# A change to a kernel

A Trainium2 kernel in Tile. Each change is traced through the code before it is run; then its result is given, and at the end why.

## The inputs

From the reference program:

~~~python
D_MODEL = 1024
BATCH = 1
SEQ = 1024
DEPTH = 1
DEC_BATCH = 8
DEC_SEQ = 1
PAST_LEN = 4096
PAGE_SIZE = 128
H_A = 4
DH_A = 64
DV_A = 2 * DH_A
D_A = H_A * DV_A
H_B = 8
P_B = 64
D_B = H_B * P_B
G_B = 2
N_B = 128
CONV_B = D_B + 2 * G_B * N_B
H_C = 4
DK_C = 128
DV_C = 128
D_C = H_C * DV_C
CONV_C = 2 * H_C * DK_C + D_C
CONV_W = 4
D_MIX = D_A + D_B + D_C
IN_SPLITS = (2 * H_A * DH_A, 2 * H_A * DH_A, D_A, CONV_B, H_B, CONV_C, H_C, H_C, D_MIX)
N_IN = sum(IN_SPLITS)
REL_BUCKETS = 32
REL_MAX_DIST = 128
Q_BLOCK = 128
CHUNK = 64
EPS = 1e-6
POOL_NUM = 5
POOL_DEN = 4
kernel_name = 'hybrid_diffattn_ssd_gdn_decoder_step'
~~~

## The kernel

This version passes the check below. Parts that the changes do not touch are left out, as marked.

~~~python
import math
from contextlib import ExitStack, contextmanager
import concourse.bass as bass
import concourse.tile as tile
from concourse import bass_isa, mybir
from concourse.masks import make_identity
from concourse._compat import with_exitstack
F32 = mybir.dt.float32
F32R = mybir.dt.float32r
BF16 = mybir.dt.bfloat16
I32 = mybir.dt.int32
AF = mybir.ActivationFunctionType
ALU = mybir.AluOpType
AX = mybir.AxisListType
PSUM = bass.MemoryType.PSUM
DRAM = bass.MemoryType.DRAM
P = 128
D = 1024
T = 1024
NT = T // P
NS = 8
NTOK = T + NS
CH = 344
NPG = 32
# ... lines 25 to 38 stand in the diff
NL = 4
E_CMB = "v"
E_EM = "gv"
E_HT = "g"
E_O = "s"
E_WO = "v"
E_SX = "gv"
E_SA = "v"
E_SY = "gv"
E_VD = "g"
# ... lines 49 to 54 left out
WB = 3
# ... lines 56 to 69 left out
EPS = 1e-6
NEG = -1.0e30
LAM_INIT = 0.8 - 0.6 * math.exp(0.0)
CQ, CK, CV, CX, CDT, CG, CB, CA, CZ = 0, 512, 1024, 1536, 2560, 2568, 4104, 4108, 4112
# ... lines 74 to 79 left out
def bl(ap, n):
    return ap.unsqueeze(len(ap.shape)).broadcast_to(list(ap.shape) + [n])
def bm(ap, n):
    return ap.unsqueeze(1).broadcast_to([ap.shape[0], n] + list(ap.shape[1:]))
# ... lines 84 to 92 left out
):
    nc = tc.nc
    V, S, G, TE, SP = nc.vector, nc.scalar, nc.gpsimd, nc.tensor, nc.sync
    const = ctx.enter_context(tc.tile_pool(name="const", bufs=1))
    up = ctx.enter_context(tc.tile_pool(name="up", bufs=NU))
    hp = ctx.enter_context(tc.tile_pool(name="hp", bufs=NH))
    sp = ctx.enter_context(tc.tile_pool(name="sp", bufs=2))
    kvp = ctx.enter_context(tc.tile_pool(name="kvp", bufs=2))
# ... lines 101 to 109 left out
    dr = ctx.enter_context(tc.tile_pool(name="dr", bufs=1, space=DRAM))
    top = ExitStack()
    hx = top.enter_context(tc.tile_pool(name="hx", bufs=16))
    wp = top.enter_context(tc.tile_pool(name="wp", bufs=4))
    LD, ST = SP, SP
# ... lines 115 to 122 left out
    def nm(s):
        uid[0] += 1
        return f"{s}_{uid[0]}"
    def unit(shape, dt=F32, n="u"):
        return up.tile(shape, dt, tag="u", name=nm(n))
    def half(shape=(P, 512), dt=F32, n="h"):
        return hp.tile(list(shape), dt, tag="h", name=nm(n))
    RING = {}
    rings = ["pm"]
    def bank(ring=None):
        r = ring or rings[-1]
        return PS[r].tile([P, 512], F32, tag="b", name=nm("b"))
    def small(shape, n, dt=F32, bufs=2):
        return sp.tile(shape, dt, tag=n, name=nm(n), bufs=bufs)
    def act(out, in_, func, bias=0.0, scale=1.0, accum=None):
        if accum is None:
            return S.activation(out, in_, func, bias=bias, scale=scale)
        return S.activation(out, in_, func, bias=bias, scale=scale, accum_out=accum)
    def tt(out, a, b, op):
        return V.tensor_tensor(out=out, in0=a, in1=b, op=op)
    EN = {"v": V, "g": G}
# ... lines 144 to 146 left out
        return V.scalar_tensor_tensor(out=out, in0=a, scalar=s, in1=b, op0=op0, op1=op1)
    def rsqrt(out, ms, n):
        p = out.shape[0]
        t = small([P, 16], "rsq")[0:p, 0:n]
        act(t, ms, AF.Ln)
        act(out, t, AF.Exp, scale=-0.5)
        tt(t, out, out, ALU.mult)
        tt(t, t, ms, ALU.mult)
        V.tensor_scalar(out=t, in0=t, scalar1=-0.5, scalar2=1.5, op0=ALU.mult, op1=ALU.add)
        tt(out, out, t, ALU.mult)
    def exp_ln_tables(after=None):
        if after is None:
# ... lines 159 to 162 left out
    def w_load(c0, queue=S):
        r = []
        for k0 in (0, 4):
            w32 = wp.tile([P, 4, P], F32, tag="w32", name=nm("w32"), bufs=2)
            queue.dma_start(out=w32, in_=w_in[0, k0 * P:(k0 + 4) * P, c0:c0 + P].rearrange("(k p) c -> p k c", p=P))
            r.append(w32)
        return r
    def w_split(w32, into=None):
        hi, lo = into or w_tiles()
        act(hi, w32, AF.Copy)
        G.tensor_tensor(out=lo, in0=w32, in1=hi.bitcast(F32), op=ALU.subtract)
        return [(hi[:, k], lo[:, k]) for k in range(4)]
    def w_split2(raw, into=None):
        r = []
        for i, w32 in enumerate(raw):
            r += w_split(w32, into and [t[:, 4 * i:4 * i + 4] for t in into])
        return r
    def w_tiles():
        hi = wp.tile([P, 4, P], F32R, tag="whi", name=nm("whi"), bufs=WB)
        lo = wp.tile([P, 4, P], F32R, tag="wlo", name=nm("wlo"), bufs=WB)
        return hi, lo
    raw = w_load(CQ, SP)
    c9 = unit([P, D], n="c9")
# ... lines 186 to 190 left out
    def x_load(t):
        xt = unit([P, D], n="xt")
        SP.dma_start(out=xt[0:P if t < NT else NS],
                     in_=x_prompt[0, t * P:(t + 1) * P, :] if t < NT else x_sample.rearrange("b l d -> (b l) d"))
        xs_t.append(xt)
# ... lines 196 to 202 left out
    ones = const.tile([P, P], F32, name="ones")
    G.memset(ones, 1.0)
    triu = const.tile([P, P], F32, name="triu")
    G.memset(triu, 1.0)
    G.affine_select(out=triu, in_=triu, pattern=[[1, P]], compare_op=ALU.is_ge, fill=0.0,
                    base=0, channel_multiplier=-1)
    mk = half([P, 2, 2, P], n="mk")
    G.memset(mk, 0.0)
    for c in range(2):
        for kd in range(2):
            G.affine_select(out=mk[:, c, kd], in_=mk[:, c, kd], pattern=[[1, P]], compare_op=ALU.is_ge,
# ... lines 214 to 225 left out
    SP.dma_start(out=vrow[105:109], in_=ssm_norm_g[0].rearrange("(t p) -> t p", p=P))
    SP.dma_start(out=vrow[109:110], in_=gdn_norm_g)
    for t in range(4, NT + 1):
        x_load(t)
    if LEAD > 3:
        lead_w.append(w_split2(w_load(CQ + P, SP), [kvp.tile([P, 8, P], F32R, tag="kt", name=nm("wk"), bufs=KB) for _ in range(2)]))
    pst = bank()
    TE.transpose(pst[:, 0:NV], vrow[0:NV, :], ident[0:NV, 0:NV])
    vec = const.tile([P, NV], F32, name="vec")
# ... lines 235 to 242 stand in the diff
    zfd = dr.tile([12, P, T], F32, name="zfd")
    gd = dr.tile([9, D], F32, name="gd")
    qd = dr.tile([NS, 512], F32, name="qd")
    bcd = dr.tile([NS, 2, 2, P], F32, name="bcd")
    invd = dr.tile([3, 4, 4, 8, 32, 32], F32, name="invd")
    relw = dr.tile([4, P, 384], F32, name="relw")
    def drive(*streams):
        st = [[g, float(total), 0.0] for g, total in streams]
        while st:
            s = min(st, key=lambda e: e[2] / e[1])
            try:
                rings.append(RING.get(s[0], rings[-1]))
                with boost(OFF.get(s[0], 0)):
                    s[2] += next(s[0])
            except StopIteration:
                st.remove(s)
# ... lines 259 to 273 left out
    G.memset(cT, 0.0)
# ... lines 275 to 278 left out
    G.memset(ss, 1.0)
    rst = const.tile([P, 9], F32, name="rst")
    def ada_load(q, tile):
        was = []
        for k0 in range(0, 8, 2):
# ... lines 284 to 287 left out
            was.append(wa)
        return was
    def ada_mod(q, was):
        ps = bank()
# ... lines 292 to 297 left out
        pt = bank()
        TE.transpose(pt[:, 0:P], modS, ident)
        ks = slice(2 * q, 2 * q + 2)
        tt(modT[:, :, ks], pt[:, 0:P].rearrange("p (s i r) -> p s i r", s=2, r=32)[:, :, :, 0:9],
           bl(vec[:, 0:16].rearrange("p (s k) -> p s k", s=2)[:, :, ks], 9), ALU.add)
        V.tensor_scalar_add(scT[:, ks], scT[:, ks], 1.0)
    junk = unit([P, 2, D], BF16, n="junk")
    def x_square(t):
        r = P if t < NT else NS
        if t % 2:
            V.tensor_tensor_reduce(out=junk[0:r, 1], in0=xs_t[t][0:r], in1=xs_t[t][0:r], scale=1.0, scalar=0.0,
                                   op0=ALU.mult, op1=ALU.add, accum_out=ss[0:r, t:t + 1])
        else:
            act(junk[0:r, 0], xs_t[t][0:r], AF.Square, accum=ss[0:r, t:t + 1])
    def x_norm(a, b):
        V.tensor_scalar(out=ss[:, a:b], in0=ss[:, a:b], scalar1=1.0 / D, scalar2=EPS, op0=ALU.mult, op1=ALU.add)
# ... lines 314 to 317 left out
    def hx_tile():
        return hx.tile([P, NTOK], F32, tag="hx", name=nm("hx"))
    xT = [hx_tile() for _ in range(7)]
    xT.append(unit([P, NTOK], n="xT"))
    adas = [ada_load(q, hx_tile if q < 2 else lambda: unit([P, D], n="wa")) for q in range(2)]
    xsT = half([P, 8, NS], n="xsT")
    for hf in range(2):
        for t in range(4 * hf, 4 * hf + 4 + hf):
            x_square(t)
        x_norm(4 * hf, 4 * hf + 4 + hf)
        for k in range(8):
            pst = bank()
            for i in range(4):
                TE.transpose(pst[:, i * P:(i + 1) * P], xs_t[4 * hf + i][:, k * P:(k + 1) * P], ident)
            sl = slice(hf * 512, hf * 512 + 512)
            if k % 2:
                S.copy(xT[k][:, sl], pst)
# ... lines 335 to 340 left out
    adas += [ada_load(q, lambda: unit([P, D], n="wa")) for q in range(2, 4)]
    hh, hl = [], []
    def h_make(q):
        ada_mod(q, adas[q])
        adas[q] = None
        ks = slice(2 * q, 2 * q + 2)
        hs = half([P, 2, NS], n="hs")
        tt(hs, xsT[:, ks], scT[:, ks, 1:9], ALU.mult)
        tt(hs, hs, shT[:, ks, 1:9], ALU.add)
        for k in range(2 * q, 2 * q + 2):
            x = xT[k]
            h, l = (hx.tile([P, NTOK], F32R, tag="hx", name=nm("hh")) for _ in range(2))
            V.tensor_copy(x[:, T:NTOK], hs[:, k % 2])
            for sl in (slice(0, 512), slice(512, T)):
                V.tensor_scalar(out=x[:, sl], in0=x[:, sl], scalar1=scT[:, k, 0:1], scalar2=shT[:, k, 0:1], op0=ALU.mult, op1=ALU.add)
            for sl in (slice(0, CH), slice(CH, 2 * CH), slice(2 * CH, NTOK)):
                S.copy(h[:, sl], x[:, sl])
                G.tensor_tensor(out=l[:, sl], in0=x[:, sl], in1=h[:, sl].bitcast(F32), op=ALU.subtract)
            xT[k] = None
            hh.append(h)
            hl.append(l)
    def proj_fm(items, ws, extra=0):
        def cols(n, halo):
            h0 = halo if n else 0
            N = CH + h0 + (h0 & 1)
            return N, h0, slice((n + 1) * CH - N, (n + 1) * CH)
        ps = [bank("pj" if i < 2 else "pm") for i in range(LEAD)]
        for k in range(8):
            for i in range(LEAD):
                N, h0, sl = cols(i % 3, items[i // 3][2])
                hi, lo = ws[i // 3][k]
                for e, (a, b) in enumerate(((hi, hh), (hi, hl), (lo, hh))):
# ... lines 373 to 379 left out
        ps = ws[:-1] = []
        w = ws.pop()
        for j, (c0, sink, halo) in enumerate(items):
# ... lines 383 to 386 left out
            for n in range(LEAD % 3 if j == LEAD // 3 else 0, 3):
# ... lines 388 to 390 left out
                for k in range(8):
                    hi, lo = w[k]
                    for a, b in ((hi, hh), (hi, hl), (lo, hh)):
# ... lines 394 to 420 left out
    tt(w16r[:, :, 16:32], w16, w16r[:, :, 0:16].bitcast(F32), ALU.subtract)
    b16 = const.tile([P, 16], F32, name="b16")
    G.memset(b16, 0.0)
    G.memset(a16, 0.0)
    SP.dma_start(out=b16[:, 0:8], in_=ssm_dt_bias.broadcast_to([P, 8]))
    SP.dma_start(out=b16[:, 12:16], in_=gdn_dt_bias.broadcast_to([P, 4]))
    SP.dma_start(out=a16[:, 0:8], in_=ssm_A_log.broadcast_to([P, 8]))
    SP.dma_start(out=a16[:, 12:16], in_=gdn_A_log.broadcast_to([P, 4]))
# ... lines 429 to 432 left out
    def small_cols():
        s16 = unit([P, NTOK], n="s16")
        for n in range(3):
            ps = bank("pj")
            sl = slice(n * CH, (n + 1) * CH)
# ... lines 438 to 440 left out
            S.copy(s16[0:32, sl], ps[0:32, 0:CH])
# ... lines 442 to 444 left out
        TE.matmul(pst[0:NS, 128:144], s16[0:32, T:NTOK], sel16, start=True, stop=True, skip_group_check=True)
        X = half([P, 9, 16], n="X")
        G.memset(X[:, 8, :], 0.0)
        tt(X[:, 0:8, :], pst[:, 0:128].rearrange("p (t c) -> p t c", c=16), bm(b16, 8), ALU.add)
        tt(X[0:NS, 8, :], pst[0:NS, 128:144], b16[0:NS, :], ALU.add)
        Lp = half([P, 9, 16], n="Lp")
        act(Lp, X, AF.Abs)
        act(Lp, Lp, AF.Exp, scale=-1.0)
        act(Lp, Lp, AF.Ln, bias=1.0)
        stt(spl, X, 0.0, Lp, ALU.max, ALU.add)
        stt(lnb, X[:, :, 8:12], 0.0, Lp[:, :, 8:12], ALU.min, ALU.subtract)
# ... lines 456 to 459 left out
        TE.matmul(pst[:, 128:256], ones, dA[:, 0:8, :], start=True, stop=True)
# ... lines 461 to 464 left out
        tt(dec, gt, gc, ALU.subtract)
        act(dec, dec, AF.Exp)
        yield 9.0
    def rms_scale(m, n, p, w):
        V.tensor_scalar(out=m, in0=m, scalar1=1.0 / w, scalar2=EPS, op0=ALU.mult, op1=ALU.add)
# ... lines 470 to 472 left out
    def finish_head(o, m, col):
        r = rms_scale(m, 8, P, P)
        tt(o, o, bl(r, P), ALU.mult)
        ST.dma_start(out=mixd[0:T, col:col + P].rearrange("(t p) c -> p t c", p=P), in_=o)
    def finish_sample(o, col):
        o3 = o.rearrange("p (h d) -> p h d", d=P)
        sq = half([NS, 4, P], n="sqs")
        act(sq, o3, AF.Square)
        m = small([P, 8], "hns_m")[0:NS, 0:4]
        V.tensor_reduce(out=m, in_=sq, axis=AX.X, op=ALU.add)
        r = rms_scale(m, 4, NS, P)
        tt(o3, o3, bl(r, P), ALU.mult)
        ST.dma_start(out=mixd[T:NTOK, col:col + 512], in_=o)
# ... lines 486 to 491 stand in the diff
            if n == 0:
                qt[0] = unit([P, NTOK], n="qT")
# ... lines 494 to 500 stand in the diff
        def sink(n, ps):
            if n == 0:
                kt[0] = unit([P, NTOK], n="kT")
            k = kt[0]
            S.copy(k[:, n * CH:(n + 1) * CH], ps)
# ... lines 506 to 512 stand in the diff
                    t = 4 * hf + i
                    TE.transpose(pst[:, i * P:(i + 1) * P], k[:, t * P:(t + 1) * P], ident)
                ko = half([P, 4, P], n="ko")
                V.tensor_copy(ko, pst.rearrange("p (t d) -> p t d", d=P))
                ST.dma_start(out=k_prompt[0, 0, hf * 512:(hf + 1) * 512, h, :].rearrange("(t p) d -> p t d", p=P), in_=ko)
        return (CK + h * P, sink, 0)
    def v_item(h):
        vt = [None]
        def sink(n, ps):
            if n == 0:
                vt[0] = unit([P, NTOK], n="vT")
            v = vt[0]
            S.copy(v[:, n * CH:(n + 1) * CH], ps)
            if n < 2:
                return
            V.tensor_copy(vSf[:, h, :], v[:, T:NTOK])
            for hf in range(2):
                pst = bank()
                for i in range(4):
                    t = 4 * hf + i
                    TE.transpose(pst[:, i * P:(i + 1) * P], v[:, t * P:(t + 1) * P], ident)
                vo = half([P, 4, P], n="vo")
                V.tensor_copy(vo, pst.rearrange("p (t d) -> p t d", d=P))
                rows = slice(hf * 512, (hf + 1) * 512)
                ST.dma_start(out=vd[rows, h * P:(h + 1) * P].rearrange("(t p) d -> p t d", p=P), in_=vo)
                ST.dma_start(out=v_prompt[0, 0, rows, h, :].rearrange("(t p) d -> p t d", p=P), in_=vo)
        return (CV + h * P, sink, 0)
    def sample_v():
        pst = bank()
        for h in range(4):
# ... lines 543 to 580 stand in the diff
                bias_load(h)
            for i, c_ in attn_head(h, q, *cur):
                yield c_
                if i == 4 and h < 3 and nxt is None:
                    nxt = attn_load(h + 1)
    def attn_head(h, q, kT, vh):
        o = unit([P, 8, P], n="oA")
# ... lines 588 to 594 stand in the diff
            e = [ap_[0].tile([P, T], F32, tag="e", name=nm("e"), bufs=NE)[:, 0:L] for _ in range(2)]
# ... lines 596 to 603 stand in the diff
            V.reciprocal(rz[:, 2:4], rz[:, 0:2])
            tt(rz[:, 1:2], rz[:, 0:1], rz[:, 3:4], ALU.mult)
            tt(rz[:, 1:2], rz[:, 1:2], nlam, ALU.mult)
            EN[E_CMB[i % len(E_CMB)]].scalar_tensor_tensor(out=e[0], in0=e[1], scalar=rz[:, 1:2], in1=e[0], op0=ALU.mult, op1=ALU.add)
            return e[0], rz
        def turn(i, e):
            wTs = []
            for j0 in range(0, i + 1, 4):
                nb = min(4, i + 1 - j0)
                pt = bank(RT)
                for j in range(nb):
                    TE.transpose(pt[:, j * P:(j + 1) * P], e[:, (j0 + j) * P:(j0 + j + 1) * P], ident)
                wT = ap_[0].tile([P, 4, P], F32, tag="wT", name=nm("wT"), bufs=NW)
                S.copy(wT[:, 0:nb, :], pt[:, 0:nb * P].rearrange("p (j q) -> p j q", q=P))
                wTs.append(wT)
            return wTs
        def weigh(i, wTs, rz):
            po = bank(RT)
            for j in range(i + 1):
                TE.matmul(po[:, 0:P], wTs[j // 4][:, j % 4, :], vh[:, j, :], start=(j == 0), stop=(j == i))
            if E_O == "s":
                act(o[:, i, :], po[:, 0:P], AF.Copy, scale=rz[:, 2:3])
# ... lines 626 to 628 left out
            act(jk, o[:, i, :], AF.Square, accum=sm[:, i:i + 1])
        st1 = st2 = None
        for i in range(NT + 2):
            if i < NT:
                cur = scores(i)
                if i % 2:
                    q.pop(0)
                    g = 4 * h + i // 2 + 2
                    if g < 16:
                        q.append(q_load(g // 4, g % 4))
                yield i, 0.45 * (i + 1)
            if st2 is not None:
# ... lines 641 to 643 left out
            if st1 is not None:
# ... lines 645 to 650 left out
    G.memset(lsg, 1.0)
    pt32 = const.tile([1, NS * NPG], I32, name="pt32")
    SP.dma_start(out=pt32, in_=page_table.rearrange("b n -> (b n)").unsqueeze(0))
    V.tensor_scalar(out=pt32, in0=pt32, scalar1=0, scalar2=NPOOL - 1, op0=ALU.max, op1=ALU.min)
    regs = {}
    rb0 = small([P, 2, 4], "rb0", bufs=1)
    SP.dma_start(out=rb0[:, 0], in_=rel_bias[0:1, :].broadcast_to([P, 4]))
    SP.dma_start(out=rb0[:, 1], in_=rel_bias[31:32, :].broadcast_to([P, 4]))
    tt(rb0[:, 0], rb0[:, 0], rb0[:, 1], ALU.subtract)
# ... lines 660 to 662 left out
    G.memset(wz, 0.0)
# ... lines 664 to 666 left out
    def sample_q():
        t = half([NS, 4, P], n="qN")
        qkN.append(t)
# ... lines 670 to 672 left out
        S.copy(t, pst[0:NS, :].rearrange("p (h d) -> p h d", d=P))
        SP.dma_start(out=qd, in_=t.rearrange("p h d -> p (h d)"))
    def sample_k():
# ... lines 676 to 679 left out
        S.copy(t, pst[0:NS, :].rearrange("p (h d) -> p h d", d=P))
# ... lines 681 to 684 left out
        V.tensor_reduce(out=slf, in_=prod, axis=AX.X, op=ALU.add)
# ... lines 686 to 689 left out
        TE.matmul(pst[:, 0:64], ones[0:NS, :], slfd, start=True, stop=True)
        V.tensor_copy(slfb, pst[:, 0:64].rearrange("p (b a) -> p b a", a=8))
    def page_numbers(src, i):
        with ExitStack() as es:
            if len(pages) >= PQ:
                es.enter_context(tc.issue_after(pages[-PQ].ins))
            _, r = nc.values_load_multi_w_load_instructions(
                pt32[0:1, i:i + 4], engines=[SP.engine], min_val=0, max_val=NPOOL - 1,
                skip_runtime_bounds_check_because="the page table is clamped to the pool when it is loaded")
        regs[src.tensor.name] = r
    def page(src, i, dst):
        if i % 4 == 0:
            page_numbers(src, i)
        r = regs[src.tensor.name][i % 4]
        pages.append(SP.dma_start(out=dst, in_=src[0, bass.ds(r, 1)].rearrange("o p h d -> p (o h d)")))
# ... lines 705 to 712 left out
    def k_pages(b, qb, lg, g):
        kt = kvp.tile([P, 2, 512], F32, tag="kt", name=nm("kt"), bufs=KB)
        for j in range(2):
            page(cache_k, b * NPG + 2 * g + j, kt[:, j, :])
        with behind_gdn():
            (G if g % KG[0] == KG[0] - 1 else V).tensor_tensor(out=kt, in0=kt, in1=bm(qb, 2), op=ALU.mult)
            V.tensor_reduce(out=lg[:, 2 * g:2 * g + 2, :], in_=kt.rearrange("p j (a d) -> p j a d", d=64), axis=AX.X, op=ALU.add)
    def page_softmax(b, lg):
# ... lines 721 to 723 left out
        V.tensor_reduce(out=mx, in_=lg.rearrange("p g a -> p a g"), axis=AX.X, op=ALU.max)
        tt(mx, mx, slfb[:, b, :], ALU.max)
        pmx = small([P, 8], "spm")
        G.partition_all_reduce(pmx, mx, channels=P, reduce_op=bass_isa.ReduceOp.max)
        tt(lg, lg, bm(pmx, NPG), ALU.subtract)
        act(lg, lg, AF.Exp)
        es = small([P, 8], "ses")
        tt(es, slfb[:, b, :], pmx, ALU.subtract)
        act(es, es, AF.Exp)
        sm = small([P, 8], "ssm")
        V.tensor_reduce(out=sm, in_=lg.rearrange("p g a -> p a g"), axis=AX.X, op=ALU.add)
        tot = small([P, 8], "sto")
        G.partition_all_reduce(tot, sm, channels=P, reduce_op=bass_isa.ReduceOp.add)
# ... lines 737 to 741 left out
        if b > 0:
            G.memset(wz[:, :, 4 * b - 4:4 * b], 0.0)
# ... lines 744 to 748 left out
    def v_load(b, g):
        vt = kvp.tile([P, 2, 512], F32, tag="vt", name=nm("vt"), bufs=VB)
        for j in range(2):
            page(cache_v, b * NPG + 2 * g + j, vt[:, j, :])
        vq.append((b, g, vt))
# ... lines 754 to 759 left out
    def sample_attention():
        for b in range(NS + 1):
            if b < NS:
                qb = half(n="qb")
                SP.dma_start(out=qb, in_=qd[b:b + 1, :].broadcast_to([P, 512]))
# ... lines 765 to 790 left out
        V.tensor_reduce(out=hm, in_=ident.rearrange("p (a h) -> p h a", h=4), axis=AX.X, op=ALU.add)
        sb = small([P, NS], "sb", bufs=1)
        V.tensor_reduce(out=sb, in_=ident.rearrange("p (j b h) -> p b j h", b=NS, h=4), axis=AX.XY, op=ALU.add)
# ... lines 794 to 798 left out
        S.copy(oS, pst[0:NS, :])
# ... lines 800 to 802 left out
    def silu_flush():
        for y, bias, done in late_silu:
            i = act(y, y, AF.Silu, bias=bias)
        exp_ln_tables(i)
        for y, bias, done in late_silu:
            done(y)
        late_silu.clear()
    def conv_item(c0, wb, ws, ti, tj, done, flush, silu_bias=0.0):
        wv = [vec[:, wb + i * ws + ti:wb + i * ws + ti + 1] for i in range(4)]
        cur = [None]
        def sink(n, ps):
            if n == 0:
                cur[0] = unit([P, T], n="cy")
# ... lines 816 to 819 left out
            act(y[:, c0_:c0_ + m], ps[:, o:o + m], AF.Copy, scale=wv[3])
            for i in range(3):
# ... lines 822 to 824 left out
                if i == 2 and E_CV == "g":
                    t = half([P, CH], n="ct")[:, 0:m - s_]
                    act(t, ps[:, q:q + m - s_], AF.Copy, scale=wv[i])
                    G.tensor_tensor(out=yv, in0=yv, in1=t, op=ALU.add)
                else:
                    stt(yv, ps[:, q:q + m - s_], wv[i], yv, ALU.mult, ALU.add)
            if n == 2:
                V.tensor_copy(tail[:, tj, :], ps[:, o + m - 3:o + m + NS])
                late_silu.append((y, silu_bias, done))
# ... lines 834 to 837 left out
    def z_item(j):
        cur = [None]
        def done(y):
            V.tensor_copy(zS[:, j, :], y[:, T:NTOK])
            S.dma_start(out=zfd[j], in_=y[:, 0:T])
        def sink(n, ps):
            if n == 0:
                cur[0] = unit([P, NTOK], n="zf")
            S.copy(cur[0][:, n * CH:(n + 1) * CH], ps)
            if n == 2:
                late_silu.append((cur[0], 0.0, done))
# ... lines 849 to 851 left out
    def ada_gate():
        psg = bank()
        for r in range(4):
            for kh in range(2):
                k = 4 * kh + r
                wa = unit([P, D], n="wg")
                LD.dma_start(out=wa, in_=w_ada[0, k * P:(k + 1) * P, 2048:3072])
# ... lines 859 to 864 left out
        gb = unit([9, D], n="gb")
        LD.dma_start(out=gb, in_=b_ada[0:1, 2048:3072].broadcast_to([9, D]))
        for nb in range(2):
            ns = slice(nb * 512, (nb + 1) * 512)
# ... lines 869 to 875 left out
        yield 1.0
    s16r = const.tile([16, 8], F32R, name="s16r")
    V.tensor_tensor(out=s16r, in0=ident[0:16, 0:8], in1=ident[0:16, 8:16], op=ALU.add)
    LNS = -0.5 * math.log(128.0)
    graw = {}
    eye8 = const.tile([P, 8, 32], F32, name="eye8")
    G.memset(eye8, 0.0)
    for g in range(4):
        G.memset(eye8[32 * g:32 * g + 32].rearrange("p c i -> p (c i)")[:, g:256:36], 1.0)
# ... lines 885 to 911 stand in the diff
        gch = gc[:, :, 12 + h]
        rl = small([P, 2, 8], "rl")
        tt(rl[:, 0], gch, lnb[:, 0:8, h], ALU.add)
        tt(rl[:, 0], rl[:, 0], lnr[:, 1], ALU.add)
        tt(rl[:, 1], gch, lnr[:, 0], ALU.add)
        V.tensor_scalar_add(rl[:, 1], rl[:, 1], LNS)
        bs = small([P, 8], "bs")
        tt(bs, lnr[:, 1], gch, ALU.subtract)
        f2 = small([P, 2, 8], "f2")
# ... lines 921 to 930 left out
        tt(nr[:, :, 1], rl, nrr.bitcast(F32), ALU.subtract)
        pt = bank()
# ... lines 933 to 936 left out
        LT = unit([P, 8, P], n="LT")
        AT = unit([P, 8, P], n="AT")
        yield 1.0
        for c2 in range(4):
# ... lines 941 to 943 left out
            for i in range(2):
                c = 2 * c2 + i
                TE.matmul(ex[:, i * 256:(i + 1) * 256], s16r[:, c:c + 1].broadcast_to([16, P]), rt,
                          start=False, stop=(i == 1), skip_group_check=True)
                cs = slice(c * P, (c + 1) * P)
                TE.matmul(kq[:, i * 256:i * 256 + P], kT[:, cs], kT[:, cs], start=True, stop=True)
                TE.matmul(kq[:, i * 256 + P:i * 256 + 256], kT[:, cs], qT[:, cs], start=True, stop=True)
            em = half([P, 2, 2, P], n="em")
            for i in range(2):
                c = 2 * c2 + i
                act(em[:, i], ex[:, i * 256:(i + 1) * 256].rearrange("p (k l) -> p k l", l=P), AF.Exp, bias=bs[:, c:c + 1])
# ... lines 955 to 958 left out
        for b in range(4):
            bsl = slice(32 * b, 32 * b + 32)
            S.dma_start(out=invd[0, h, b].rearrange("c s l -> s c l"), in_=LT[bsl, :, bsl])
        Dm = unit([P, 32, 32], n="Dm")
# ... lines 963 to 967 left out
        with tc.issue_after(ld.ins):
            G.memset(T64[0:32, :, 32:64], 0.0)
        G.tensor_copy(out=U[:, 0:8], in_=eye8)
        gstep.clear()
        yield W1
        for j in range(31):
# ... lines 974 to 976 left out
            step = tt(U[:, 0:m, j + 1:32], U[:, 0:m, j + 1:32], tv, ALU.subtract)
# ... lines 978 to 981 left out
        for b in range(4):
            bsl = slice(32 * b, 32 * b + 32)
            S.dma_start(out=Uf[bsl, :, bsl], in_=invd[1, h, b].rearrange("c s l -> s c l"))
        kb = unit([P, 8, P], n="kb")
        tt(kb, kN, bl(f2[:, 0], P), ALU.mult)
        G.tensor_tensor(out=kN, in0=kN, in1=bl(fkd, P), op=ALU.mult)
        yield W2
        for hf in range(2):
            pt = bank()
            cs = slice(4 * hf, 4 * hf + 4)
            for i in range(4):
                TE.transpose(pt[:, i * P:(i + 1) * P], Uf[:, 4 * hf + i, :], ident)
            p3 = pt.rearrange("p (c d) -> p c d", d=P)
            for b in range(3):
                bsl = slice(32 * b, 32 * b + 32)
                o0 = 32 if b == 1 else 0
                S.copy(T64[bsl, cs, o0:o0 + 32], p3[bsl, :, bsl])
# ... lines 999 to 1002 left out
        for c in range(8):
            cc = slice(c * 32, c * 32 + 32)
            TE.matmul(pA[32:64, cc], LT[0:32, c, 32:64], T64[0:32, c, 0:32], start=True, stop=True)
            TE.matmul(pB[96:128, cc], LT[64:96, c, 96:128], T64[64:96, c, 0:32], start=True, stop=True)
        S.copy(xs1[32:64], pA[32:64, 0:256].rearrange(v32, i=32))
        S.copy(xs1[96:128], pB[96:128, 0:256].rearrange(v32, i=32))
        yield 1.0
        pA, pB = bank(), bank()
        for c in range(8):
            cc = slice(c * 32, c * 32 + 32)
# ... lines 1013 to 1023 left out
        S.copy(xs2[64:128], pA[64:128, :].rearrange(v32, i=64))
# ... lines 1025 to 1031 left out
        for c2 in range(2):
            pu, pw = bank(), bank()
            for i in range(4):
                c, sl = 4 * c2 + i, slice(i * P, (i + 1) * P)
                TE.matmul(pu[:, sl], Uf[:, c, :], vb[:, c, :], start=True, stop=True)
                TE.matmul(pw[:, sl], kb[:, c, :], Uf[:, c, :], start=True, stop=True)
            S.copy(u[:, 4 * c2:4 * c2 + 4], pu.rearrange("p (c d) -> p c d", d=P))
            V.tensor_copy(w[:, 4 * c2:4 * c2 + 4], pw.rearrange("p (c d) -> p c d", d=P))
            yield 1.7
        o = unit([P, 8, P], n="oC")
        St = None
        for c in range(8):
            cs = slice(c * P, (c + 1) * P)
            ps = bank()
            vn = u[:, 0, :]
            if c > 0:
                TE.matmul(ps[:, 0:P], w[:, c, :], St, start=True, stop=True)
                TE.matmul(ps[:, P:256], qT[:, cs], St, start=True, stop=True)
                vn = small([P, P], "vn")
                tt(vn, u[:, c, :], ps[:, 0:P], ALU.add)
                act(o[:, c, :], ps[:, P:256], AF.Copy, scale=f1[:, c:c + 1])
# ... lines 1053 to 1058 left out
            else:
                V.tensor_copy(Sn, ps[:, 256:384])
                S.copy(o[:, c, :], ps[:, 384:512])
            St = Sn
            yield 5.0
        S.dma_start(out=gdn_prompt[0, 0, h], in_=St)
        m = small([P, 8], "sm")
        for hf in range(2):
            sq = half([P, 4, P], n="sqo")
            act(sq, o[:, 4 * hf:4 * hf + 4], AF.Square)
            V.tensor_reduce(out=m[:, 4 * hf:4 * hf + 4], in_=sq, axis=AX.X, op=ALU.add)
        finish_head(o, m, 1024 + h * P)
        yield 1.0
# ... lines 1072 to 1082 stand in the diff
            j = hq([P, 256], "snj")[0:p]
            act(j, y[:, g * 256:(g + 1) * 256], AF.Square, accum=m[:, g:g + 1])
        r = rms_scale(m, 2, p, 256)
        for g in range(2):
            if E_N == "s":
                act(y[:, g * 256:(g + 1) * 256], y[:, g * 256:(g + 1) * 256], AF.Copy, scale=r[:, g:g + 1])
            else:
                V.tensor_scalar_mul(y[:, g * 256:(g + 1) * 256], y[:, g * 256:(g + 1) * 256], r[:, g:g + 1])
    def ssd():
        nr = hq([P, 2, 8, 8], "nrs")
# ... lines 1093 to 1095 left out
        tt(nr[:, 1], gc[:, :, 0:8], nrr.bitcast(F32), ALU.subtract)
        pt = bank()
# ... lines 1098 to 1101 left out
        V.tensor_tensor(out=sel, in0=ident[:, 0:64], in1=ident[:, 64:128], op=ALU.add)
# ... lines 1103 to 1106 left out
        for c in range(8):
            cs = slice(c * P, (c + 1) * P)
            Y = u3([P, 8, P], "Y")
            LD.dma_start(out=Y, in_=yxd[:, :, cs].rearrange("t p c -> p t c"))
            zb = hq([P, 4, P], "zb")
            LD.dma_start(out=zb, in_=zfd[4:8, :, cs].rearrange("j p c -> p j c"))
# ... lines 1113 to 1116 left out
            xdt = hq([P, 8, 64], "xdt")
            tt(xdt, p8, bl(spl[:, c, 0:8], 64), ALU.mult)
            yv = hq([P, 8, 64], "yv")
            tt(yv, p8, bl(dsk, 64), ALU.mult)
            xe = hq([P, 8, 64], "xe")
            G.tensor_tensor(out=xe, in0=xdt, in1=bl(dec[:, c, 0:8], 64), op=ALU.mult)
# ... lines 1123 to 1126 left out
            bg = hq([P, 4, P], "bg")
            S.copy(bg, pb.rearrange("p (g n) -> p g n", n=P))
            yield 2.0
            pd = bank(RD)
            for g in range(2):
                ex = bank()
                TE.matmul(ex, identb, masks, start=True, stop=False, skip_group_check=True)
                for i in range(4):
                    r = c * 8 + 4 * g + i
                    TE.matmul(ex[:, i * P:(i + 1) * P], sel[:, r:r + 1].broadcast_to([P, P]), rts,
                              start=False, stop=(i == 3), skip_group_check=True)
                em = hq([P, 4, P], "ems")
                for i in range(4):
                    act(em[:, i], ex[:, i * P:(i + 1) * P], AF.Exp, bias=ngc[:, c, 4 * g + i:4 * g + i + 1])
# ... lines 1141 to 1149 left out
            hN = hq([P, 8, 64], "hT")
            n8 = pn.rearrange("p (h q) -> p h q", q=64)
            if c > 0:
# ... lines 1153 to 1155 left out
                yo = hq([P, 8, 64], "yo")
                tt(yo, po.rearrange("p (h q) -> p h q", q=64), bl(egc[:, c, 0:8], 64), ALU.mult)
                G.tensor_tensor(out=yv, in0=yv, in1=yo, op=ALU.add)
                tte(E_HT, hN, hT, bl(egt[:, c, 0:8], 64), ALU.mult)
                tt(hN, hN, n8, ALU.add)
            else:
                S.copy(hN, n8)
# ... lines 1163 to 1169 left out
            ST.dma_start(out=mixd[cs, 512:1024], in_=yf)
            yield 2.0
        pt = bank()
        hf = hT.rearrange("p h q -> p (h q)")
        for t in range(4):
            TE.transpose(pt[:, t * P:(t + 1) * P], hf[:, t * P:(t + 1) * P], ident)
        ho = hq([P, 4, P], "ho")
        S.copy(ho, pt.rearrange("p (t n) -> p t n", n=P))
        ST.dma_start(out=ssm_prompt[0, 0].rearrange("h p n -> (h p) n").rearrange("(t q) n -> q t n", q=P), in_=ho)
    def conv_state(blocks):
        for b in blocks:
# ... lines 1181 to 1184 left out
            S.copy(tn, pt[0:11, :])
# ... lines 1186 to 1188 left out
    def conv_sample(state, base, n, wb, bias):
        out = const.tile([P, n, NS], F32, name=nm("cs"))
        cb = half([P, n, 24], n="cb")
        for j0 in range(0, n, 8):
            m = min(8, n - j0)
            st = unit([24, D], n="cst")
            LD.dma_start(out=st[:, 0:m * P], in_=state[0].rearrange("b i c -> (b i) c")[:, j0 * P:(j0 + m) * P])
            pt = bank()
            for i in range(m):
                TE.transpose(pt[:, i * 24:(i + 1) * 24], st[:, i * P:(i + 1) * P], ident[0:24, 0:24])
# ... lines 1199 to 1205 left out
        if bias is not None:
            tt(out, out, bl(vec[:, bias:bias + n], NS), ALU.add)
        exp_ln_tables(act(out, out, AF.Silu))
        return out
    def ssd_sample(xb):
# ... lines 1211 to 1213 left out
        for j, src in enumerate((spl[0:NS, 8, 0:8], edA, dsk[0:NS])):
            xw = hq([NS, 8, 64], "xw")
            V.tensor_copy(xw, bl(src, 64))
# ... lines 1217 to 1224 left out
        pt = bank()
        TE.transpose(pt[0:32, 0:P], xb[:, 4:8, :].rearrange("p x b -> p (x b)"), ident)
        bcr = hq([32, P], "bcr")
# ... lines 1228 to 1232 left out
        for q in range(4):
            st = u3([P, 2, 4, P], "sst")
            LD.dma_start(out=st, in_=state_ssm[0, 2 * q:2 * q + 2].rearrange("b h p n -> b (h p) n").rearrange("b (t q) n -> q b t n", q=P))
# ... lines 1236 to 1256 left out
        pt = bank()
# ... lines 1258 to 1264 left out
    def gdn_sample_step(qk):
        pt = bank()
# ... lines 1267 to 1270 left out
        sq = hq([32, 2, P], "gsq")
        act(sq, R[:, 0:2, :], AF.Square)
        m = small([32, 2], "gsm", bufs=1)
        V.tensor_reduce(out=m, in_=sq, axis=AX.X, op=ALU.add)
# ... lines 1275 to 1277 left out
        V.tensor_scalar(out=R[:, 0, :], in0=R[:, 0, :], scalar1=rr[:, 0:1], scalar2=128.0 ** -0.5, op0=ALU.mult, op1=ALU.mult)
# ... lines 1279 to 1282 left out
        pt = bank()
# ... lines 1284 to 1287 left out
        V.tensor_reduce(out=hm, in_=ident[0:32, 0:32].rearrange("p (h b) -> p h b", b=NS), axis=AX.X, op=ALU.add)
# ... lines 1289 to 1291 left out
        V.tensor_reduce(out=bgr, in_=b2, axis=AX.X, op=ALU.add)
        act(bgr[:, 1:2], bgr[:, 1:2], AF.Exp)
        be = small([32, 1], "gbe", bufs=1)
# ... lines 1295 to 1298 left out
        pt = bank()
# ... lines 1300 to 1305 left out
        pt = bank()
# ... lines 1307 to 1333 left out
        V.tensor_reduce(out=qkd, in_=pq, axis=AX.X, op=ALU.add)
# ... lines 1335 to 1358 left out
    def w_out_tile(pool, page_tag):
        if pool is kvp:
            return kvp.tile([P, D], F32R, tag=page_tag, name=nm("wo"), bufs=KB)
        return unit([P, D], F32R, n="wo") if pool is up else pool.tile([P, D], F32R, tag="wo", name=nm("wo"))
    def w_out_load(n, pool):
        for _ in range(n):
# ... lines 1365 to 1367 left out
            hi, lo = w_out_tile(pool, "kt"), w_out_tile(pool, "vt")
# ... lines 1369 to 1376 left out
        for _ in g:
# ... lines 1378 to 1416 left out
    V.tensor_reduce(out=l2, in_=ltmp, axis=AX.X, op=ALU.add)
# ... lines 1418 to 1424 left out
    V.tensor_scalar(out=rb, in0=rb, scalar1=rb[:, 31:32], scalar2=None, op0=ALU.subtract)
# ... lines 1426 to 1456 left out
        ps = pages_of(SF[1] * f)
# ... lines 1458 to 1469 left out
    u3p = btop.enter_context(tc.tile_pool(name="u3p", bufs=NU3))
    h3p = btop.enter_context(tc.tile_pool(name="h3p", bufs=NH3))
    ap_.append(btop.enter_context(tc.tile_pool(name="ap", bufs=1)))
    use["half"] = lambda shape, dt, n: h3p.tile(list(shape), dt, tag="h3", name=nm(n))
    use["unit"] = lambda shape, dt, n: u3p.tile(shape, dt, tag="u3", name=nm(n))
# ... lines 1475 to 1485 left out
    for (g, _), r, p in zip(sts, (RA, RG, RB, RS, RO, RO), PA):
# ... lines 1487 to 1491 left out
    mp = top.enter_context(tc.tile_pool(name="mp", bufs=5))
    woc = top.enter_context(tc.tile_pool(name="woc", bufs=20 - NA - 2 * KB))
    def row(n):
        return unit([P, D], n=n)
# ... lines 1496 to 1498 left out
    LD.dma_start(out=gate, in_=gd[0:1, :].broadcast_to([P, D]))
    fg = unit([P, D], n="fg")
    LD.dma_start(out=fg, in_=final_norm_g.unsqueeze(0).broadcast_to([P, D]))
    def dve_rms_scale(m, p):
        V.tensor_scalar(out=m, in0=m, scalar1=1.0 / D, scalar2=EPS, op0=ALU.mult, op1=ALU.add)
        r = small([P, 1], "rn_r")[0:p]
        w = small([P, 1], "rn_w")[0:p]
        V.tensor_scalar(out=r.bitcast(I32), in0=m.bitcast(I32), scalar1=1, scalar2=None, op0=ALU.logical_shift_right)
        V.tensor_scalar(out=r.bitcast(I32), in0=r.bitcast(I32), scalar1=-1, scalar2=0x5f3759df, op0=ALU.mult, op1=ALU.add)
        for _ in range(3):
# ... lines 1509 to 1515 left out
        LD.dma_start(out=xr, in_=xsrc)
        tt(y, y, xr, ALU.add)
        m = small([P, 1], "fn_m")[0:p]
        act(xr, y, AF.Square, accum=m)
# ... lines 1520 to 1522 left out
    def split_mix(pt, zt):
        p3 = pt.rearrange("p (k r) -> p k r", r=P)
        hi = mp.tile([P, 4, P], F32R, tag="mh", name=nm("mh"))
        lo = mp.tile([P, 4, P], F32R, tag="ml", name=nm("ml"))
        if zt is not None:
            tt(zt, p3, zt, ALU.mult)
            p3 = zt
        S.copy(hi, p3)
        (V if zt is None else G).tensor_tensor(out=lo, in0=p3, in1=hi.bitcast(F32), op=ALU.subtract)
# ... lines 1532 to 1551 left out
        ps = [None, None]
# ... lines 1553 to 1564 left out
        LD.dma_start(out=xr, in_=x_prompt[0, rows, :])
# ... lines 1566 to 1581 left out
    def sample_out():
        pt = bank()
# ... lines 1584 to 1592 left out
        p3 = pt[:, 0:96].rearrange("p (k b) -> p k b", b=NS)
# ... lines 1594 to 1600 left out
        LD.dma_start(out=gateS, in_=gd[1:9, :])
# ... lines 1602 to 1630 left out
def kernel(**inputs):
# ... lines 1632 to 1638 left out
    for name in _INS:
        a = _np.ascontiguousarray(inputs[name])
        arrays[f"in_{name}_dram"] = a
        args.append(nc.dram_tensor(f"in_{name}_dram", a.shape, _mybir.dt.from_np(a.dtype), kind="ExternalInput").ap())
    for i, (shape, dtype) in enumerate(_OUTS):
        dt = _mybir.dt.from_np(_np.dtype(dtype))
        args.append(nc.dram_tensor(f"out_{i}_dram", shape, dt, kind="ExternalOutput").ap())
# ... lines 1646 to 1649 left out
~~~

## The check

Each version is built for the chip and then run in the instruction-level simulator with its race detector on. The run must end, and the outputs must be finite and agree with the reference within bounds. A version can fail by a data race, a semaphore race, a deadlock, NaN or inf, wrong values, a read of memory that it has not written, or a refusal by the build. The simulator fills memory that was never written with NaN and refuses most reads of bytes that still belong to an earlier tile. Tile gives a tile its slot at its first write; tiles of one tag take their slots in the order in which the code first writes them, while other ready work may be reordered; a deadlock over slots is found when the kernel is built. The race detector takes semaphore waits and drains, with what follows from them, as order. Queue order serves between TensorE's matmuls and transposes, except in the row-tile case below; on another engine it does not order a compute instruction's write after an earlier compute instruction's read, whatever the distance. It also counts as data races, when nothing orders them, two engines on one PSUM bank and 32-partition quadrant, reads included; two matmuls from different row tiles of one tiling mode into one bank and quadrant; and two Pool instructions in which different Q7 cores both read or both write the same 16 partitions, the cores being counted from each operand's start partition. A wait on an engine's compute instruction covers its earlier compute instructions. Most reads of SBUF or PSUM bytes last written under another tensor's name are refused, padding included.

## Change 1, to the kernel above

~~~diff
--- before.py
+++ after.py
@@ -25,14 +25,15 @@
 NPOOL = 320
 VB = 3
 NA = 2
-NH3 = 10
+NH3 = 9
 NE = 5
 NW = 4
+NQ = 2
 KG0 = 1
 KG1 = 1
 KB = 3
 SF = [0.05, 0.70]
-OB = 100
+OB = 50
 OS = 0
 OE = 0
 GF = .75
@@ -235,8 +236,8 @@
     V.tensor_copy(vec, pst[:, 0:NV])
     V.tensor_scalar_mul(vec[:, 104:105], vec[:, 104:105], 1.0 - LAM_INIT)
     mixd = dr.tile([NTOK, 3 * 512], F32, name="mixd")
-    qfd = dr.tile([4, P, T], F32, name="qfd")
-    kfd = dr.tile([4, P, T], F32, name="kfd")
+    qfd = dr.tile([4, 2, P, T], F32, name="qfd")
+    kfd = dr.tile([4, 2, P, T], F32, name="kfd")
     vd = dr.tile([T, 512], F32, name="vd")
     ycd = dr.tile([12, P, T], F32, name="ycd")
     yxd = dr.tile([8, P, T], F32, name="yxd")
@@ -486,6 +487,12 @@
     qkS = const.tile([P, 2, 4, NS], F32, name="qkS")
     vSf = const.tile([P, 4, NS], F32, name="vSf")
     vS = const.tile([NS, 512], F32, name="vS")
+    def split_store(x, dst):
+        hi, lo = unit([P, T], F32R, n="shi"), unit([P, T], F32R, n="slo")
+        S.copy(hi, x[:, 0:T])
+        G.tensor_tensor(out=lo, in0=x[:, 0:T], in1=hi.bitcast(F32), op=ALU.subtract)
+        S.dma_start(out=dst[0], in_=hi.bitcast(F32))
+        S.dma_start(out=dst[1], in_=lo.bitcast(F32))
     def q_item(h):
         qt = [None]
         def sink(n, ps):
@@ -494,7 +501,7 @@
             S.mul(qt[0][:, n * CH:(n + 1) * CH], ps, 0.125)
             if n == 2:
                 V.tensor_copy(qkS[:, 0, h, :], qt[0][:, T:NTOK])
-                S.dma_start(out=qfd[h], in_=qt[0][:, 0:T])
+                split_store(qt[0], qfd[h])
         return (CQ + h * P, sink, 0)
     def k_item(h):
         kt = [None]
@@ -506,7 +513,7 @@
             if n < 2:
                 return
             V.tensor_copy(qkS[:, 1, h, :], k[:, T:NTOK])
-            S.dma_start(out=kfd[h], in_=k[:, 0:T])
+            split_store(k, kfd[h])
             for hf in range(2):
                 pst = bank()
                 for i in range(4):
@@ -543,38 +550,51 @@
             TE.transpose(pst[0:NS, h * P:(h + 1) * P], vSf[:, h, :], ident)
         S.copy(vS, pst[0:NS, :])
         ST.dma_start(out=v_sample.rearrange("a b l h d -> (a b l) (h d)"), in_=vS)
+    use = {"half": half, "unit": unit}
+    def hq(shape, n, dt=F32):
+        return use["half"](shape, dt, n)
+    def u3(shape, n):
+        return use["unit"](shape, F32, n)
     QC = 256
     ap_ = []
-    qms = []
     def q_load(h, j):
-        t = qms[(h * (T // QC) + j) % len(qms)]
+        if ap_:
+            qh = ap_[0].tile([P, 2, QC], F32R, tag="qh", name=nm("qh"), bufs=NQ)
+            ql = ap_[0].tile([P, QC], F32R, tag="ql", name=nm("ql"), bufs=NQ)
+        else:
+            qh, ql = half([P, 2, QC], F32R, n="qh"), half([P, QC], F32R, n="ql")
+        js = slice(j * QC, (j + 1) * QC)
+        for r in range(2):
+            LD.dma_start(out=qh[64 * r:64 * r + 64].bitcast(F32), in_=qfd[h, 0, :, js].rearrange("(m p) c -> p m c", p=64))
+        LD.dma_start(out=ql.bitcast(F32), in_=qfd[h, 1, :, js])
+        return qh, ql
+    def attn_load(h):
+        ks = []
         for m in range(2):
-            r_ = slice(64 * m, 64 * m + 64)
-            LD.dma_start(out=t[r_, m], in_=qfd[h, r_, j * QC:(j + 1) * QC])
-        return t
-    def attn_load(h):
-        kT = unit([P, T], n="kTh")
-        LD.dma_start(out=kT, in_=kfd[h])
+            k = unit([P, T], F32R, n="kTh")
+            ms = slice(64 * m, 64 * m + 64)
+            for e in range(2):
+                r = 64 * (m ^ e)
+                LD.dma_start(out=k[r:r + 64].bitcast(F32), in_=kfd[h, e, ms])
+            ks.append(k)
         vh = unit([P, 8, P], n="vh")
         LD.dma_start(out=vh, in_=vd[:, h * P:(h + 1) * P].rearrange("(t p) c -> p t c", p=P))
-        return kT, vh
+        return ks, vh
     bts, first = [], []
+    zero = const.tile([P, 1], F32, name="zero")
+    G.memset(zero, 0.0)
     def bias_load(h):
-        LD.dma_start(out=bts[h % 2][:, T - 256:T], in_=bass.AP(
+        LD.dma_start(out=bts[h % 2][:, 256:512], in_=bass.AP(
             tensor=relw.tensor, offset=relw[h].offset + 127, ap=[[383, P], [1, 256]]))
     def attention_begin():
         for h in range(2):
-            bts.append(unit([P, T], n="bt"))
-            G.memset(bts[h][:, 0:T - 256], 0.0)
+            bts.append(half(n="bt"))
+            G.memset(bts[h][:, 0:256], 0.0)
             bias_load(h)
-        for _ in range(3):
-            t = half([P, 2, QC], n="qm")
-            for m in range(2):
-                G.memset(t[64 - 64 * m:128 - 64 * m, m], 0.0)
-            qms.append(t)
-        first.extend(([q_load(0, 0), q_load(0, 1)], attn_load(0)))
+        first.extend(([q_load(0, 0)], attn_load(0)))
     def attention():
         q, nxt = first
+        q.append(q_load(0, 1))
         for h in range(4):
             cur, nxt = nxt, None
             if h >= 2:
@@ -588,7 +608,7 @@
         sm = small([P, 8], "sm")
         def scores(i):
             L = (i + 1) * P
-            pieces = [(0, min(512, L))] + ([(512, L)] if L > 512 else [])
+            pieces = ([(0, L - 512)] if L > 512 else []) + [(max(0, L - 512), L)]
             mx = small([P, 2, 2], "mx")
             nmx = small([P, 2], "nmx")
             rz = small([P, 4], "rz", bufs=4)
@@ -596,8 +616,13 @@
             for m in range(2):
                 for j, (a, b) in enumerate(pieces):
                     ps = bank()
-                    TE.matmul(ps[:, 0:b - a], q[0][:, m, (i % 2) * P:(i % 2 + 1) * P], kT[:, a:b], start=True, stop=True)
-                    V.tensor_tensor_reduce(out=e[m][:, a:b], in0=ps[:, 0:b - a], in1=bts[h % 2][:, T - L + a:T - L + b], scale=1.0,
+                    qh, ql = q[0]
+                    ts = slice((i % 2) * P, (i % 2 + 1) * P)
+                    r_ = slice(64 * m, 64 * m + 64)
+                    TE.matmul(ps[:, 0:b - a], qh[:, m, ts], kT[m][:, a:b], start=True, stop=False)
+                    TE.matmul(ps[:, 0:b - a], ql[r_, ts], kT[m][r_, a:b], start=False, stop=True)
+                    bias = bts[h % 2][:, 512 - (b - a):512] if b == L else zero.broadcast_to([P, b - a])
+                    V.tensor_tensor_reduce(out=e[m][:, a:b], in0=ps[:, 0:b - a], in1=bias, scale=1.0,
                                            scalar=-3.0e38, op0=ALU.add, op1=ALU.max, accum_out=mx[:, m, j:j + 1])
                 V.tensor_reduce(out=nmx[:, m:m + 1], in_=mx[:, m, 0:len(pieces)], axis=AX.X, op=ALU.max, negate=True)
                 act(e[m], e[m], AF.Exp, bias=nmx[:, m:m + 1], accum=rz[:, m:m + 1])
@@ -885,27 +910,32 @@
     def gdn_head(h):
         qT, kT, vT = graw.pop(h)
         ssq = small([P, 2, 8], "ssq")
+        sqs = []
+        for src in (qT, kT):
+            for hf in range(2):
+                sqs.append(half(n="sq"))
+                act(sqs[-1], src[:, hf * 512:hf * 512 + 512], AF.Square)
+            yield 0.7
+        pt = bank()
+        for c in range(16):
+            TE.matmul(pt[:, c:c + 1], sqs[c // 4][:, (c % 4) * P:(c % 4 + 1) * P], ones[:, 0:1], start=True, stop=True)
+        V.tensor_scalar_add(ssq, pt[:, 0:16].rearrange("p (j c) -> p j c", c=8), EPS)
         kN = unit([P, 8, P], n="kN")
         vb = unit([P, 8, P], n="vb")
         bt_h = beta[:, 0:8, h]
         for hf in range(2):
             cs = slice(4 * hf, 4 * hf + 4)
-            for j, src in enumerate((qT, kT, vT)):
+            for src in (kT, vT):
                 pt = bank()
                 for i in range(4):
                     c = 4 * hf + i
                     TE.transpose(pt[:, i * P:(i + 1) * P], src[:, c * P:(c + 1) * P], ident)
                 p3 = pt.rearrange("p (c d) -> p c d", d=P)
-                if j < 2:
-                    sq = half([P, 4, P], n="sq")
-                    act(sq, p3, AF.Square)
-                    V.tensor_reduce(out=ssq[:, j, cs], in_=sq, axis=AX.X, op=ALU.add)
-                if j == 1:
+                if src is kT:
                     S.copy(kN[:, cs, :], p3)
-                if j == 2:
+                else:
                     tt(vb[:, cs, :], p3, bl(bt_h[:, cs], P), ALU.mult)
                 yield 0.7
-        V.tensor_scalar_add(ssq, ssq, EPS)
         lnr = small([P, 2, 8], "lnr")
         act(lnr, ssq, AF.Ln)
         V.tensor_scalar_mul(lnr, lnr, -0.5)
@@ -1072,11 +1102,6 @@
     GDN_ALL = 6 * 0.7 + 1.0 + 6.0 + W1 + 31 * 0.5 + W2 + 1 + 1 + 1.5 + 1 + 1 + 3.4 + 40 + 1
     dsk = const.tile([P, 8], F32, name="dsk")
     SP.dma_start(out=dsk, in_=ssm_D.broadcast_to([P, 8]))
-    use = {"half": half, "unit": unit}
-    def hq(shape, n, dt=F32):
-        return use["half"](shape, dt, n)
-    def u3(shape, n):
-        return use["unit"](shape, F32, n)
     def ssd_norm(y, p):
         m = small([P, 2], "sn_m")[0:p]
         for g in range(2):
~~~

### Trace

1. The hunks in order.
- `NH3` 10 to 9, new `NQ = 2`, `OB` 100 to 50: slots of `h3p`, bufs of tags `qh` and `ql`, one constant whose use is not printed.
- `qfd`, `kfd` become `[4, 2, P, T]`: a hi plane and a lo plane per head.
- New `split_store`: two F32R `unit` tiles, a ScalarE copy, a GpSimd subtract, two stores.
- `q_item`, `k_item` call it in place of one store.
- `use`, `hq`, `u3` move up; `q_load` makes F32R tiles `qh`, `ql`; `attn_load` makes two F32R `kTh` units; new `zero`; `bts` shrinks to `half` `[P, 512]`; the `qm` tiles and their memsets go; `q_load(0, 1)` moves into `attention`.
- `scores`: new `pieces`, two F32R matmuls per piece, bias from `bts` or `zero`.
- `gdn_head`: `ssq` comes from 16 one-column matmuls over four `sq` halves.
- The old definitions of `use`, `hq`, `u3` are removed.

2. `split_store`. `S.copy(hi, x[:, 0:T])` followed by `G.tensor_tensor(out=lo, in0=x[:, 0:T], in1=hi.bitcast(F32), ...)` has only SBUF operands, all from partition 0, so GpSimd may take them. Both stores read F32 views into F32 DRAM, with no cast on the ScalarE queue. `dst[0]` and `dst[1]` are written in full, `[P, T]` each, before any load of `qfd` or `kfd`.

3. Contents of `qh`. The source `qfd[h, 0, :, js].rearrange("(m p) c -> p m c", p=64)` has shape `[64, 2, 256]`; for r = 0 and r = 1 it lands in partitions 0:64 and 64:128. So `qh[p, m]` and `qh[64 + p, m]` both hold hi of q row `64m + p`. All 128 partitions are written, which replaces the removed zero memsets. `ql` holds lo of all 128 rows.

4. Contents of `kT[m]`, with `r = 64 * (m ^ e)`. m=0: e=0 puts hi rows 0:64 at partitions 0:64, e=1 puts lo rows 0:64 at 64:128. m=1: e=0 puts hi rows 64:128 at 64:128, e=1 puts lo at 0:64. The first matmul gives qhi·khi + qhi·klo for map m. The second reads `ql[r_, ts]` and `kT[m][r_, a:b]` with `r_ = 64m:64m+64`, where `kT[m]` holds hi, giving qlo·khi. The three-term product is right for both m.

5. PSUM use of the pair. `start=True` on the K=128 matmul clears the bank's bits on all four quadrants; the K=64 matmul has `start=False` and adds on the same columns. For m=1 it runs at row position 64, both operands starting at partition 64. Does this count as two row tiles of one tiling mode in one bank? Each piece takes a fresh `bank()`, holding one full-array matmul and one 64-row matmul, which are different tiling modes. Successive pieces are separate tiles; a reused slot is released only after the `tensor_tensor_reduce` has read it, and that read waits on the last matmul.

6. `pieces` and bias. i=0: L=128, `[(0,128)]`, bias `bts[:, 384:512]`; before it was `[T-128:T]`, the last 128 columns. i=3: `[(0,512)]`, bias `[0:512]`, zeros then the 256 loaded columns. i=4: `[(0,128), (128,640)]`, the first with `zero`, the second with all of `bts`. i=7: `[(0,512), (512,1024)]`. The old tile was zero outside its last 256 columns, so the values agree. Widths are multiples of 128, at most 512. `zero` is set by `G.memset` under its own name, and the reduce has one PSUM input only.

7. The q queue. `first` holds `q_load(0,0)`; `attention` appends `q_load(0,1)`. At odd i the head is popped and `g = 4h + i//2 + 2` is loaded: h=0, i=1 gives g=2; h=3, i=3 gives g=15; i=5 gives 16, skipped. At most two are live, matching `NQ = 2`. The load of g=2 needs a slot of tag `qh`; the popped tile's last reader is `scores(1)`, traced before the load, so no cycle arises here. Whether `ap_` is filled when `attention_begin` runs is in left-out lines; both branches give the same shapes.

8. Slot demand on tag `u`. Per head `attn_load` now takes 3 units against 2, with the next head prefetched at i=4: 6 against 4. The two `bt` units are freed, so the peak is unchanged. On tag `h`, three `qm` go and two `bt` plus possibly `qh`, `ql` of g=0 come. `split_store` holds two more units beside `qt` or `kt` briefly. `NU` and `NH` are not printed, so this cannot be summed.

9. Space in the late phase, per partition. `qh` is 2×256×4 = 2048 B ×2, `ql` is 1024 B ×2: +6144 B in `ap`. `NH3` gives back one slot of about 2048 B. Net growth is about 4 KiB; the total cannot be formed. Whether nine `h3` slots suffice for `ssd` depends on lines partly left out.

10. `gdn_head`. `sqs` = q half 0, q half 1, k half 0, k half 1. For c=0: `sqs[0][:, 0:128]`; c=7: `sqs[1][:, 384:512]`, q chunk 7; c=15: `sqs[3][:, 384:512]`, k chunk 7. Contraction over partitions (features) with `ones[:, 0:1]` gives per-token sums; column c = 8j + chunk, matching `"p (j c) -> p j c", c=8`. Each matmul has `start=True, stop=True`; the Trainium skill, "PSUM — Partial Sum Buffer", states that such a start clears bits and leaves data, so earlier columns survive. Only columns 0:16 are read. Yields are 2 + 4 = 6 of 0.7, agreeing with `GDN_ALL`. Four halves are live across one yield.

11. Dtype of the new matmul operands. `qh`, `ql`, `kTh` are F32R tiles whose only writers are DMAs through `.bitcast(F32)`. The Trainium skill, "DMA: Bandwidth & Descriptors", states that a float32r destination always casts and that casts need the GpSimd queue; the F32 view makes these plain copies, legal on `LD`. Does the build accept an F32R matmul operand whose last writer wrote it as F32? The printed F32R operands in `w_split`, `h_make`, `split_mix`, `w16r` and `s16r` are written by an engine with an F32R output, even weights loaded from DRAM, which are split on chip after the load. Here the matmul at `qh[:, m, ts]` consumes bytes with no rounding writer in SBUF. The values are rounded before the DRAM trip, but the writing instruction does not show it. The Trainium skill does not say whether the build checks this, so the suspicion stays open; no printed line closes it.

12. Weighing. The indexing, bias, accumulation and ordering steps close, which makes wrong values, unwritten reads and races unlikely. Open are the F32-written F32R operands of step 11 and the 4 KiB growth of step 9, both of which would show as a refusal at build, ahead of any run, and the slot counts of steps 8 to 10, which would show as a deadlock at build. None is certain from the printed lines. The operand of step 11 is the one new pattern present on every schedule, so a build refusal is forecast, with a pass next.

Verdict before the run: the build refuses it (chance of passing: 40 in 100).

### Result

The version passed the check.

## Why change 1 passed

A near version deadlocked:

~~~text
DeadlockException: Deadlock detected!
Tile ql_1654_11160 (needed by I-11162, InstTensorTensor from kernel.py::562) is waiting for a slot of tag 'h3' of pool 'h3p' (bufs=10); all of that tag's slots are held by bg_1605_10903, gR_1432_10143, gwr_1510_10433, hT_1565_10696, qh_1653_11159, qst_1652_11156, xdt_1601_10892, xe_1603_10896, yv_1602_10894, zb_1599_10885.
Tile b_1734_11411 (needed by I-11412, InstMatmult from kernel.py::616) is waiting for a slot of tag 'b' of pool 'ps' (bufs=2); all of that tag's slots are held by b_1732_11401, b_1733_11405.
[cut]
~~~

From that version to this one (the hunks that bear on the fault; 5 others are left out):

~~~diff
--- before.py
+++ after.py
@@ -26,7 +26,8 @@
 VB = 3
 NA = 2
-NH3 = 10
+NH3 = 9
 NE = 5
 NW = 4
+NQ = 2
 KG0 = 1
 KG1 = 1
@@ -552,24 +559,22 @@
     ap_ = []
     def q_load(h, j):
-        st = hq([P, 2, QC], "qst")
+        if ap_:
+            qh = ap_[0].tile([P, 2, QC], F32R, tag="qh", name=nm("qh"), bufs=NQ)
+            ql = ap_[0].tile([P, QC], F32R, tag="ql", name=nm("ql"), bufs=NQ)
+        else:
+            qh, ql = half([P, 2, QC], F32R, n="qh"), half([P, QC], F32R, n="ql")
+        js = slice(j * QC, (j + 1) * QC)
         for r in range(2):
-            LD.dma_start(out=st[64 * r:64 * r + 64], in_=qfd[h, :, j * QC:(j + 1) * QC].rearrange("(m p) c -> p m c", p=64))
-        qh = hq([P, 2, QC], "qh", F32R)
-        ql = hq([P, QC], "ql", F32R)
-        S.copy(qh, st)
-        for m in range(2):
-            r_ = slice(64 * m, 64 * m + 64)
-            G.tensor_tensor(out=ql[r_], in0=st[r_, m], in1=qh[r_, m].bitcast(F32), op=ALU.subtract)
+            LD.dma_start(out=qh[64 * r:64 * r + 64].bitcast(F32), in_=qfd[h, 0, :, js].rearrange("(m p) c -> p m c", p=64))
+        LD.dma_start(out=ql.bitcast(F32), in_=qfd[h, 1, :, js])
         return qh, ql
     def attn_load(h):
         ks = []
         for m in range(2):
-            st = use["unit"]([P, T], F32, "kst")
-            for r in range(2):
-                LD.dma_start(out=st[64 * r:64 * r + 64], in_=kfd[h, 64 * m:64 * m + 64, :])
             k = unit([P, T], F32R, n="kTh")
-            S.copy(k, st)
-            r_ = slice(64 - 64 * m, 128 - 64 * m)
-            G.tensor_tensor(out=k[r_], in0=st[r_], in1=k[r_].bitcast(F32), op=ALU.subtract)
+            ms = slice(64 * m, 64 * m + 64)
+            for e in range(2):
+                r = 64 * (m ^ e)
+                LD.dma_start(out=k[r:r + 64].bitcast(F32), in_=kfd[h, e, ms])
             ks.append(k)
         vh = unit([P, 8, P], n="vh")
~~~

The weakest place is slot demand on tag `h3`, which the change cuts to `NH3 = 9`. The near version was built with ten slots, and its `q_load` drew three tiles from them through `hq`: `qst`, `qh` and `ql`.

The message lists ten holders. Eight belong to other streams (`bg`, `gR`, `gwr`, `hT`, `xdt`, `xe`, `yv`, `zb`) and two to `q_load` (`qh`, `qst`). The subtract I-11162 writes `ql` and reads `st` and `qh`, so neither is freed until `ql` has a slot. The other eight were likely waiting behind stalled work; the message is cut before it shows the whole cycle.

The rule comes from the message: a first write waits while all slots of its tag are held.

This version keeps the q tiles out of `h3`, with `ap_[0].tile(..., tag="qh", ..., bufs=NQ)` and the same for `ql`. DMAs fill them directly, with no staging tile. The queue holds at most two entries, and `q.pop(0)` follows `scores(i)`, the last reader, so `NQ = 2` is enough. The eight other holders named fit in nine slots.

The F32R operands loaded through `.bitcast(F32)` were accepted by the build. Their behaviour on a chip: not run.

The trace in hindsight. Step 12 went wrong in its forecast; step 11 only left a question open. It asked "Does the build accept an F32R matmul operand whose last writer wrote it as F32?". Step 12 still forecast a refusal because this was "the one new pattern present on every schedule". That assumed a builder check on the last writer's dtype, which nothing printed states.

The printed evidence spoke for legal DMAs and rounded values; that the build accepts such operands only the run showed. The Trainium skill, "DMA: Bandwidth & Descriptors", ties the queue restriction to differing source and destination dtypes, and both sides here are F32. `S.copy(hi, x[:, 0:T])` and the subtract into `lo` write F32R outputs, as `h_make` does, and the DMAs move those bytes unchanged.

The numbers of steps 3 to 10 recount correctly: g = 2, 15, 16; 6 units before and after; 6144 − 2048 = 4096 B. The space and slot suspicions of steps 8 to 10 did not occur in this version.

To carry over. When a change loads pre-rounded F32R operands by DMA through an F32 view from the kernel's own DRAM tiles, as from `qfd` and `kfd` here, check that both sides of the DMA share a dtype and that an engine rounded the values earlier; novelty alone is no ground for forecasting a refusal. When it also shrinks a shared tag, check which tag each new tile draws from and whether an instruction needs a new slot while holding others of that tag.
